# A change to a kernel

A Trainium2 kernel in raw Bass. Each change is traced through the code before it is run; then its result is given, and at the end why.

## The inputs

From the reference program:

~~~python
D_MODEL = 1024
BATCH = 1
SEQ = 512
DEPTH = 1
HG_HEADS = 8
HG_DK = 128
HG_DV = D_MODEL // HG_HEADS
HG_CHUNK = 64
RET_HEADS = 8
RET_DV = D_MODEL // RET_HEADS
RET_DK = RET_DV // 2
RET_CHUNK = 128
ROPE_BASE = 10000.0
EPS = 1e-6
HG_Q = HG_HEADS * HG_DK
HG_V = HG_HEADS * HG_DV
RET_Q = RET_HEADS * RET_DK
RET_V = RET_HEADS * RET_DV
SPLITS = [HG_Q, HG_Q, HG_V, HG_V, RET_Q, RET_Q, RET_V, RET_V, D_MODEL, D_MODEL]
D_IN = sum(SPLITS)
DEPTH_2 = 2
N_A_LAYERS = DEPTH_2 // 2
N_B_LAYERS = DEPTH_2 - N_A_LAYERS
CONV_WIDTH = 31
HEAD_DIM = 64
N_HEADS = D_MODEL // HEAD_DIM
N_KV_HEADS = N_HEADS // 4
GROUP = N_HEADS // N_KV_HEADS
WINDOW = 128
BLOCK = 128
N_BUCKETS = 32
MAX_DISTANCE = 128
D_FF = -(-8 * D_MODEL // (3 * 256)) * 256
NEG_INF = -1e30
_drawn_inputs = setup_inputs
def setup_inputs(seed=0):
    out = dict(first_inputs(seed))
    for name, value in second_inputs(seed + 1).items():
        if name != "x":
            out[name + "_2"] = value
    return out
def setup_inputs(seed=0):
    import zlib
    import numpy as np
    out = dict(_drawn_inputs(seed))
    spreads = {}
    factors = {'norm_g': 3.268,
     'b_ada': 3.12,
     'hg_lb_logits': 7.003,
     'hg_norm_g': 8.0,
     'ret_norm_g': 8.0,
     'conv_b_pw1_2': 3.627,
     'conv_ln_b_2': 3.868,
     'norm_kv_2': 4.274,
     'sinks_2': 8.0}
    for name, (base, spread) in spreads.items():
        noise = np.random.default_rng([zlib.crc32(name.encode()), seed]).standard_normal(out[name].shape)
        drawn = base * np.exp(spread * noise) if base else spread * noise
        out[name] = __import__('jax').numpy.asarray(drawn.astype(out[name].dtype))
    for name, factor in factors.items():
        out[name] = (out[name] * factor).astype(out[name].dtype)
    return out
~~~

## The kernel

This version passes the check below. Parts that the changes do not touch are left out, as marked.

~~~python
from contextlib import ExitStack
import numpy as np
import concourse.bass as bass
from concourse import mybir
F32 = mybir.dt.float32
F32R = mybir.dt.float32r
I32 = mybir.dt.int32
ACT = mybir.ActivationFunctionType
ALU = mybir.AluOpType
AX_X = mybir.AxisListType.X
P = 128
T = 512
D = 1024
KC = D // P
NT = T // P
# ... lines 16 to 34 left out
DVE_CHUNKS = (0, 2, 3, 4)
# ... lines 36 to 44 left out
def tap_schedule():
    stop = {c: SHARED_AT if c == SHARED_CHUNK else TAPS for c in DVE_CHUNKS}
    done, bank, last, order, runs, n = {c: 0 for c in DVE_CHUNKS}, {}, {}, [], [], 0
    free = list(TAP_BANKS)
    for upto in range(1, KC + 1):
        left = sum(stop[c] - done[c] for c in DVE_CHUNKS)
        run = []
        for _ in range(TAP_RUNS[upto - 1] if upto < KC else left):
            new = [c for c in DVE_CHUNKS if c < upto and c not in bank and c not in order]
            if new and free:
                bank[new[0]] = free.pop(0)
                last[new[0]] = -1
            c = min(bank, key=lambda c: last[c])
            run.append((c, done[c], bank[c], done[c] == stop[c] - 1))
            done[c] += 1
            last[c] = n
            n += 1
            if done[c] == stop[c]:
                free.append(bank.pop(c))
                order.append(c)
        runs.append(run)
    return runs, order
TAP_PLAN, TAPS_END = tap_schedule()
FOLD = 4
TAP_SETS = -(-TAPS // FOLD)
GROUP = P // FOLD
SPREAD = (TAP_SETS - 1) * FOLD + T
GLU = PAD + T + 2
# ... lines 73 to 78 stand in the diff
    for layer in range(2):
        if layer == 1:
            sizes += [("kv", 4), ("q", KC), ("w_o", KC)]
        for part, n in enumerate(FF_PARTS):
            sizes += [(f"up{layer}{part}", 2 * n), (f"down{layer}{part}", KC)]
    at, starts = 0, {}
    for name, n in sizes:
        assert n % SLOTS == 0
        starts[name] = at
        at += n // SLOTS
    return starts, at
START, QUADS = phase_starts()
VEC = {}
_at = 0
for _name, _n in (("norm_g", KC), ("b_ada", 3 * KC), ("lb0", KC), ("lb1", KC), ("hg_norm_g", KC),
                  ("ret_norm_g", KC), ("norm_mix", 2 * KC), ("norm_ffn", 2 * KC), ("b_pw1", 2 * KC),
# ... lines 95 to 105 left out
class Steps:
    def __init__(self, eng, sem):
        self.eng, self.sem = eng, sem
        self.base, self.local, self.i, self.per = 0, 0, None, 0
    def enter(self, i, per):
        self.base, self.local, self.i, self.per = self.base + self.local, 0, i, per
    def leave(self, trips):
        assert self.local == self.per, (self.local, self.per)
        self.base, self.local, self.i, self.per = self.base + trips * self.per, 0, None, 0
# ... lines 115 to 121 left out
    def done(self, ins):
        self.mark(ins)
        self.wait()
def program(nc, weights, ada_in, c_in, xT, x_turned, vec_in, sinks_in, rel_in, ret_tab, lvl_in, eye_in, tri_in, hot_in, ident_in, taps_in,
            rel_scratch, outT):
    ctx = ExitStack()
    with ctx:
        def sb(name, shape, dt=F32, where=ctx):
            return where.enter_context(nc.sbuf_tensor(name, shape, dt))
        def sem(name):
            return ctx.enter_context(nc.semaphore(name))
        w_raw = sb("w_raw", [P, SLOTS, D])
        w_hi = sb("w_hi", [P, SLOTS, D], F32R)
        w_lo = sb("w_lo", [P, SLOTS, D], F32R)
        spread_mem = ExitStack()
        spread = sb("spread", [P, PE_CONV, FOLD, SPREAD], where=spread_mem)
        spread_mem.close()
        xa_hi = sb("xa_hi", [P, KC, T], F32R)
        x0_mem = ExitStack()
        x0 = sb("x0", [P, KC, T], where=x0_mem)
        x0_mem.close()
        xa_lo = sb("xa_lo", [P, KC, T], F32R)
        vec = sb("vec", [P, VECS])
        ones = sb("ones", [P, P])
        ident = sb("ident", [P, P])
        eps_col = sb("eps_col", [P, 1])
        mod = sb("mod", [P, 3 * KC])
        conv_gain = sb("conv_gain", [P, KC])
        r_col = sb("r_col", [P, 2, NT])
        sq = sb("sq", [P, 2, T])
        lnv = sb("lnv", [P, T])
        rstd = sb("rstd", [P, T])
        hbuf = sb("hbuf", [P, 4, T])
        sink = sb("sink", [P, AH])
        sink_neg = sb("sink_neg", [P, AH])
        row_min = sb("row_min", [P, 2, NT])
        row_all = sb("row_all", [P, 2, NT])
        row_sum = sb("row_sum", [P, 2, NT])
# ... lines 160 to 166 stand in the diff
        lower = sb("lower", [P, KC], where=first)
        one_minus = sb("one_minus", [P, KC], where=first)
        mix_gain = sb("mix_gain", [P, KC], where=first)
        lbt = sb("lbt", [P, 4, KC], where=first)
        c_col = sb("c_col", [P, 2, KC], where=first)
        gate_sum = sb("gate_sum", [P, 2], where=first)
        ada_mem = ExitStack()
        ada_w = sb("ada_w", [P, ADA_CHUNKS, D], where=ada_mem)
        c_wide = sb("c_wide", [P, 2, D], where=ada_mem)
        ada_mem.close()
        mixed = sb("mixed", [P, KC, T], where=first)
        packed = sb("packed", [P, 2, LEVELS, T // 2], where=first)
        q = sb("q", [P, 2, T], where=first)
        key = sb("key", [P, 2, T], where=first)
        cum = sb("cum", [P, 2, T], where=first)
        forget = sb("forget", [P, 2, T], where=first)
        q_far = sb("q_far", [P, 6, P], where=first)
        k_far = sb("k_far", [P, 3, P], where=first)
        val = sb("val", [P, NT, 2, 2 * P], where=first)
        rqk = sb("rqk", [P, 2, T], where=first)
        gates = sb("gates", [P, 4, T], where=first)
        unit = sb("unit", [P, 2, T], where=first)
# ... lines 189 to 194 stand in the diff
        xb_hi = sb("xb_hi", [P, KC, T], F32R, where=second)
        xb_lo = sb("xb_lo", [P, KC, T], F32R, where=second)
        res = sb("res", [P, KC, T], where=second)
        pack_mem = ExitStack()
        packs = sb("packs", [P, PE_CONV, FOLD * TAP_SETS, GROUP], where=pack_mem)
        pack_mem.close()
        bias = sb("bias", [P, AH, BAND], where=second)
        conv_mem = ExitStack()
        glu = sb("glu", [P, KC, GLU], where=conv_mem)
        tap_table = sb("tap_table", [P, PE_CONV * FOLD * TAP_SETS + GROUP], where=conv_mem)
        hot = sb("hot", [33, REACH + 1], where=conv_mem)
        rel = sb("rel", [33, AH], where=conv_mem)
        rel_rows = sb("rel_rows", [AH, REACH + 1], where=conv_mem)
        conv = sb("conv", [P, KC, T], where=conv_mem)
        conv_mem.close()
        attn_mem = ExitStack()
        kT = sb("kT", [P, 2, T], where=attn_mem)
        vtok = sb("vtok", [P, NT, KVH * HD], where=attn_mem)
        qT = sb("qT", [P, 2, T], where=attn_mem)
        scores = sb("scores", [P, 2, NT, BAND], where=attn_mem)
        pT = sb("pT", [P, 2, 2 * NT - 1, P], where=attn_mem)
        attn_mem.close()
        end_mem = ExitStack()
        y = sb("y", [P, KC, T], where=end_mem)
        end_mem.close()
        second.close()
        gps = ctx.enter_context(nc.psum_tensor("gps", [P, SLOTS, T], F32))
        aps = ctx.enter_context(nc.psum_tensor("aps", [P, 4, T], F32))
        shift_at = [aps[:, 1, 0:P], aps[:, 2, 0:P], aps[:, 3, 0:P], gps[:, 3, 0:P]]
        raw_in = [sem(f"raw_in{j}") for j in range(SLOTS)]
        hi_ready = [sem(f"hi_ready{j}") for j in range(SLOTS)]
        lo_ready = [sem(f"lo_ready{j}") for j in range(SLOTS)]
        tile_done = [sem(f"tile_done{j}") for j in range(SLOTS)]
        evicted = [sem(f"evicted{j}") for j in range(SLOTS)]
        bank_full = [sem(f"bank_full{b}") for b in range(4)]
        taken = [sem(f"taken{b}") for b in range(4)]
        act_own = sem("act_own")
        dve_own = sem("dve_own")
        product = sem("product")
        tap_added = sem("tap_added")
# ... lines 235 to 251 left out
        double_ready = sem("double_ready")
        second_ready = sem("second_ready")
        both_ready = sem("both_ready")
        sum_done = sem("sum_done")
        rstd_ready = sem("rstd_ready")
        h_ready = sem("h_ready")
        xh_ready = sem("xh_ready")
        x_ready = sem("x_ready")
        f_ready = sem("f_ready")
        logf_ready = sem("logf_ready")
        q_sig = sem("q_sig")
        exps_ready = sem("exps_ready")
        decay_ready = sem("decay_ready")
        prep_done = sem("prep_done")
        turn_ready = sem("turn_ready")
        rot_ready = sem("rot_ready")
# ... lines 268 to 273 stand in the diff
        m_hi = sem("m_hi")
        m_lo = sem("m_lo")
        rel_full = sem("rel_full")
        rel_copied = sem("rel_copied")
        rel_out = sem("rel_out")
        bias_in = sem("bias_in")
        res_ready = sem("res_ready")
        sig_ready = sem("sig_ready")
        taps_loaded = sem("taps_loaded")
        pack_ready = sem("pack_ready")
        spread_in = [sem(f"spread_in{m}") for m in range(PE_CONV)]
        conv_full = sem("conv_full")
        conv_copied = sem("conv_copied")
        conv_done = sem("conv_done")
        conv_sum = sem("conv_sum")
        mean_done = sem("mean_done")
# ... lines 290 to 323 left out
        products = [hbuf[:, 0, :], hbuf[:, 1, :], hbuf[:, 2, :], sq[:, 0, :], sq[:, 1, :]]
# ... lines 325 to 330 left out
        for n in range(7):
            SUMS[n] = SUMS.get(n - 1, 0) + (KC if n in (RMS_MIX, RMS_LN) else 1)
            USED[n] = USED.get(n - 1, 0) + (KC - 2 if n - 1 in (RMS_FIRST, RMS_FF0, RMS_ATTN, RMS_FF1) else 0)
# ... lines 334 to 377 left out
            with sp.Fori(START["pw2"] + 1, QUADS) as i:
                for j in range(SLOTS):
                    sp.wait_ge(lo_ready[j], i + 1)
                    load(i, j)
            for c in range(KC):
                sp.wait_ge(y_ready, c + 1)
                sp.dma_start(outT[c * P:(c + 1) * P, :], y[:, c, :]).then_inc(out_done, 16)
            sp.wait_ge(out_done, 16 * KC)
        @block.gpsimd
        def _(pool):
            TT = nc.gpsimd.tensor_tensor
            for j in range(SLOTS):
                pool.sem_inc(lo_ready[j], 1)
            def w_low(I, j):
                pool.wait_ge(hi_ready[j], I + 1)
                TT(w_lo[:, j, :], w_raw[:, j, :], w_hi[:, j, :].bitcast(F32), ALU.subtract).then_inc(lo_ready[j], 1)
# ... lines 394 to 401 stand in the diff
            w_low(START["w_out"], 3)
            with pool.Fori(START["w_out"] + 1, START["pw1"]) as i:
                for j in range(SLOTS):
                    w_low(i, j)
            for j in range(3):
                w_low(START["pw1"], j)
            def tap(i):
                c, k = POOL_TAPS[i]
                pool.wait_ge(product, i + 1)
                if i > 1:
                    pool.wait_ge(tap_added, i - 1)
                if c == SHARED_CHUNK and k == SHARED_AT:
                    pool.wait_ge(conv_done, TAPS_END.index(c) + 1)
                TT(conv[:, c, :], conv[:, c, :], products[(i - 1) % len(products)], ALU.add).then_inc(tap_added, 1)
            def taps(first, last):
                for i in range(max(first, 1), last):
# ... lines 418 to 429 left out
            total = hbuf[:, 3, :]
# ... lines 431 to 440 left out
        def _(act):
            own = Steps(act, act_own)
            def w_high(I, j):
                act.wait_ge(raw_in[j], I * 16 + 16)
                act.wait_ge(tile_done[j], I + 1)
                nc.scalar.copy(w_hi[:, j, :], w_raw[:, j, :]).then_inc(hi_ready[j], 1)
# ... lines 447 to 458 left out
            def rms_finish(n, out=rstd):
                act.wait_ge(sum_done, SUMS[n])
                own.done(nc.scalar.activation(lnv[:], aps[:, 0, :], ACT.Ln, bias=eps_col[:], scale=1.0 / D))
                nc.scalar.activation(out[:], lnv[:], ACT.Exp, scale=-0.5).then_inc(rstd_ready, 1)
# ... lines 463 to 481 left out
            for c in range(KC):
# ... lines 483 to 488 left out
                nc.scalar.activation(xa_hi[:, c, :], hbuf[:, c % 4, :], ACT.Identity, bias=mod[:, c:c + 1]).then_inc(xh_ready, 1)
            with act.Fori(0, PAIRS) as p:
                def at(c):
                    return p * (PAIR_CHUNKS // SLOTS) + (START["pairs"] + c // SLOTS)
                def chunk(c):
                    ahead(at(c), c % SLOTS)
                    return full(at(c), c % SLOTS)
                def bank(u):
                    act.wait_ge(bank_full[u % 4], p * USES[u % 4] + (u // 4 + 1))
                    return aps[:, u % 4, :]
                def decays(e):
                    act.wait_ge(exps_ready, p * 2 + (e + 1))
                    nc.scalar.activation(packed[:], packed[:], ACT.Exp)
                    nc.scalar.activation(hbuf[:, 0, :], hbuf[:, 0, :], ACT.Exp)
                    nc.scalar.activation(hbuf[:, 1, :], cum[:, e, :], ACT.Exp).then_inc(decay_ready, 1)
                def far_scores(e):
                    u = U_LV[e] + 5
                    nc.scalar.copy(at_far[:, 0:3 * P], bank(u)[:, 0:3 * P]).then_inc(taken[u % 4], 1)
# ... lines 507 to 512 stand in the diff
                        if e:
                            uo = U_AV[0][r]
                            act.wait_ge(taken[uo % 4], p * USES[uo % 4] + (uo // 4 + 2))
                        nc.scalar.activation(dst[:], bank(u), ACT.Ln, bias=eps_col[:], scale=1.0 / P)\
                            .then_inc(taken[u % 4], 1)
                    for r, dst in enumerate((lnv, rstd)):
                        u = U_NORM[e][r]
                        act.wait_ge(taken[u % 4], p * USES[u % 4] + (u // 4 + 2))
                        nc.scalar.activation(dst[:], dst[:], ACT.Exp, scale=-0.5).then_inc(hnorm, 1)
                for e in range(2):
                    nc.scalar.activation(forget[:, e, :], chunk(e), ACT.Sigmoid).then_inc(evicted[e], 1)
                act.wait_ge(gates_used, p * 4 + 1)
                for e in range(2):
                    nc.scalar.activation(sq[:, e, :], chunk(2 + e), ACT.Sigmoid).then_inc(q_sig, 1)
                tables()
                act.wait_ge(f_ready, p + 1)
# ... lines 529 to 540 left out
                def values(c, r):
                    for n in range(2):
                        b = gps[:, (c + n) % SLOTS, :]
                        nc.scalar.copy(val[:, 2 * n:2 * n + 2, r, :], b.rearrange("p (t v) -> p t v", t=2))\
                          .then_inc(evicted[(c + n) % SLOTS], 1)
                values(4, 0)
                for n in range(2):
# ... lines 548 to 551 left out
                    nc.scalar.copy(rqk[:, n, :], b).then_inc(evicted[2 + n], 1)
                    act.wait_ge(evicted[2 + n], at(6 + n) + 2)
                    for r in range(0, P, ROT_HALF):
                        o = r ^ ROT_HALF
                        last = nc.scalar.copy(unit[o:o + ROT_HALF, n, :], rqk[r:r + ROT_HALF, n, :])
# ... lines 557 to 594 left out
            for c in range(KC):
                if c in (0, KC - 1):
                    act.wait_ge(mixed_ready, 2 * PAIRS + (0 if c == 0 else 1))
                nc.scalar.copy(xa_hi[:, c, :], mixed[:, c, :]).then_inc(m_hi, 1)
# ... lines 599 to 601 left out
            def residual(phase, n, gain=None, dst=None, double=None, first_ahead=0):
                tables()
                for c in range(KC):
# ... lines 605 to 612 left out
                    if double is not None:
                        square = nc.scalar.activation(hbuf[:, c % 2, :], res[:, c, :], ACT.Square, scale=double(c))
# ... lines 615 to 617 left out
            own.done(nc.scalar.activation(lnv[:], aps[:, 0, :], ACT.Ln, bias=eps_col[:], scale=1.0 / D))
            nc.scalar.activation(rstd[:], lnv[:], ACT.Exp, scale=-0.5)
            nc.scalar.activation(sq[:, 0, :], lnv[:], ACT.Exp, scale=-1.0).then_inc(rstd_ready, 1)
            act.wait_ge(double_ready, 1)
            act.wait_ge(rstd_ready, RMS_FIRST + 1)
            own.done(nc.scalar.activation(lnv[:], sq[:, 1, :], ACT.Ln, bias=eps_col[:], scale=1.0 / D))
            nc.scalar.activation(sq[:, 0, :], lnv[:], ACT.Exp, scale=-0.5).then_inc(second_ready, 1)
# ... lines 625 to 665 left out
            rms_finish(RMS_LN, lnv)
            for c in range(KC):
                act.wait_ge(h_ready, KC + c + 1)
                nc.scalar.activation(conv[:, c, :], hbuf[:, c % 4, :], ACT.Silu, bias=vcol("ln_b", c))
                nc.scalar.activation(xa_hi[:, c, :], hbuf[:, c % 4, :], ACT.Silu, bias=vcol("ln_b", c))\
# ... lines 671 to 674 left out
            def ffn(layer, hidden, n_next, gain=None, dst=None):
                for part, n in enumerate(FF_PARTS):
                    f0 = layer * FF_CHUNKS + sum(FF_PARTS[:part])
                    with act.Fori(0, n // 2) as i:
                        I = i + START[f"up{layer}{part}"]
                        for m in range(2):
# ... lines 681 to 685 left out
                            nc.scalar.copy(hidden[:, bass.ds(i * 2 + m, 1), :], hbuf[:, 2 * m:2 * m + 1, :]).then_inc(ff_hi, 1)
# ... lines 687 to 698 left out
            own.done(nc.scalar.activation(r_col[:, 0, :], aps[:, 2, 0:NT], ACT.Ln, bias=eps_col[:], scale=1.0 / D))
            own.done(nc.scalar.activation(r_col[:, 1, :], r_col[:, 0, :], ACT.Exp, scale=-0.5))
# ... lines 701 to 705 left out
            for t in range(NT):
# ... lines 707 to 709 left out
            def probs_out(c):
                for e in range(2):
                    hh = 2 * c + e
                    act.wait_ge(pt_full, hh + 1)
                    nc.scalar.copy(pT[:, e, 0:4, :], aps[:, 2 * e, :].rearrange("p (n t) -> p n t", t=P))
                    nc.scalar.copy(pT[:, e, 4:7, :], aps[:, 2 * e + 1, 0:3 * P].rearrange("p (n t) -> p n t", t=P))\
                      .then_inc(pt_ready, 1)
            def attention_high(c):
                act.wait_ge(o_full, c + 1)
                nc.scalar.copy(xb_hi[:, c, :], gps[:, c % SLOTS, :]).then_inc(o_hi, 1)
            def attention_exp(c):
                for e in range(2):
                    hh = 2 * c + e
                    for n in range(NT):
                        s = scores[:, e, n, P if n == 0 else 0:BAND]
                        act.wait_ge(min_ready, NT * hh + n + 1)
                        nc.scalar.activation(s, s, ACT.Exp, bias=row_min[:, e, n:n + 1], scale=-1.0,
                                             accum_out=row_sum[:, e, n:n + 1])
                    nc.scalar.activation(sink_exp[:, e, :], row_min[:, e, :], ACT.Exp, bias=sink[:, hh:hh + 1])\
# ... lines 729 to 743 left out
        def _(dve):
# ... lines 745 to 751 left out
                dve.sem_inc(evicted[j], 1)
                dve.sem_inc(taken[j], 1)
            dve.sem_inc(gates_used, 1)
            dve.sem_inc(mixed_ready, 1)
            dve.sem_inc(ff_lo, 2)
            def x_build(src, gain, hi, lo):
                dve.wait_ge(rstd_ready, RMS_LN + 1)
                def h(c):
                    STT(hbuf[:, c % 4, :], src[:, c, :], gain(c), lnv[:], ALU.mult, ALU.mult).then_inc(h_ready, 1)
                for c in range(3):
                    h(c)
                for c in range(KC):
                    dve.wait_ge(xh_ready, KC * X_PW2 + c + 1)
                    TT(lo[:, c, :], src[:, c, :], hi[:, c, :].bitcast(F32), ALU.subtract).then_inc(x_ready, 1)
                    if c + 3 < KC:
                        h(c + 3)
            def gain_low(b, c, gain, hi, lo):
# ... lines 769 to 774 stand in the diff
            own.done(nc.vector.memset(at_near[:], 0.0))
            dve.wait_ge(vec_loaded, 16)
            l0, l1 = (vec[:, VEC[n]:VEC[n] + KC] for n in ("lb0", "lb1"))
            own.done(TT(lbt[:, 2, :], l0, l1, ALU.max))
            TT(lbt[:, 0, :], l0, lbt[:, 2, :], ALU.subtract)
            TT(lbt[:, 1, :], l1, lbt[:, 2, :], ALU.subtract).then_inc(lb_shift, 1)
            own.done(TT(conv_gain[:], vec[:, VEC["final_g"]:VEC["final_g"] + KC], vec[:, VEC["norm_mix"]:VEC["norm_mix"] + KC],
                        ALU.mult))
            dve.wait_ge(c_sig, 1)
            TT(c_col[:, 0, :], vec[:, VEC["c"]:VEC["c"] + KC], c_col[:, 1, :], ALU.mult).then_inc(c_col_ready, 1)
            dve.wait_ge(c_wide_ready, 1)
            own.done(TT(c_wide[:, 0, :], c_wide[:, 0, :], c_wide[:, 1, :], ALU.mult))
            def modulation(c):
                dve.wait_ge(ada_loaded[c], 16)
                col = KC + c
                own.done(nc.vector.tensor_tensor_reduce(
                    ada_w[:, 2 * c, :], ada_w[:, 2 * c, :], c_wide[:, 0, :], op0=ALU.mult, op1=ALU.add, scale=1.0,
# ... lines 792 to 794 left out
            def scaled_input(c):
# ... lines 796 to 800 left out
                STT(hbuf[:, c % 4, :], x0[:, c, :], mix_gain[:, c:c + 1], rstd[:], ALU.mult, ALU.mult).then_inc(h_ready, 1)
            def input_low(c):
                dve.wait_ge(xh_ready, c + 1)
                STT(xa_lo[:, c, :], hbuf[:, c % 4, :], mod[:, c:c + 1], xa_hi[:, c, :].bitcast(F32), ALU.add, ALU.subtract)\
# ... lines 805 to 814 left out
            own.done(nc.vector.tensor_copy(silu_c, c_wide[:, 0, :]))
            dve.wait_ge(lb_exp, 1)
            own.done(TT(lbt[:, 0, :], lbt[:, 2, :], lbt[:, 3, :], ALU.add))
            own.done(nc.vector.reciprocal(lbt[:, 1, :], lbt[:, 0, :]))
            own.done(TT(lower[:], lbt[:, 2, :], lbt[:, 1, :], ALU.mult))
            own.done(TS(one_minus[:], lower[:], -1.0, 1.0, ALU.mult, ALU.add))
            with dve.Fori(0, PAIRS) as p:
# ... lines 822 to 828 left out
                def bank(u):
                    dve.wait_ge(bank_full[u % 4], p * USES[u % 4] + (u // 4 + 1))
                    return aps[:, u % 4, :]
                def was_taken(u):
                    dve.wait_ge(taken[u % 4], p * USES[u % 4] + (u // 4 + 2))
                def exponents(e, inside=None):
                    x = cum[:, e, :]
                    for level in range(LEVELS):
                        if level == 3 and inside is not None:
                            inside()
                        TT(close(packed[:, 0, level, :], level), middle(x, level), left(x, level), ALU.subtract)
                        TT(close(packed[:, 1, level, :], level), right(x, level), middle(x, level), ALU.subtract)
                    TT(hbuf[:, 0, :].rearrange("p (e a s) -> p e a s", e=2, a=2), view(x, P - 1, [[P + 1, 2], [P, 2], [0, P]]),
                       x.rearrange("p (e a s) -> p e a s", e=2, a=2), ALU.subtract).then_inc(exps_ready, 1)
                def decayed(e):
                    dve.wait_ge(decay_ready, p * 2 + (e + 1))
                    qe, ke, grow = q[:, e, :], key[:, e, :], hbuf[:, 1, :]
# ... lines 846 to 853 left out
                    TT(k_far[:, :, :], ke[:, 0:3 * P].rearrange("p (t s) -> p t s", s=P),
                       hbuf[:, 0, 0:3 * P].rearrange("p (t s) -> p t s", s=P), ALU.mult)
                    TT(q_far[:, 1, :], qe[:, 2 * P:3 * P], grow[:, 2 * P:3 * P], ALU.mult)
                    TT(q_far[:, 3, :], qe[:, P:2 * P], grow[:, P:2 * P], ALU.mult)
                    own.done(TT(q_far[:, 5, :], qe[:, 3 * P:], grow[:, 3 * P:], ALU.mult))
                    TS(q_far[:, 0, :], q_far[:, 3, :], grow[:, 2 * P:2 * P + 1], None, ALU.mult)
                    own.done(TS(q_far[:, 4, :], q_far[:, 5, :], grow[:, 2 * P - 1:2 * P], None, ALU.mult))
                    TS(q_far[:, 2, :], q_far[:, 4, :], grow[:, 2 * P:2 * P + 1], None, ALU.mult).then_inc(prep_done, 1)
                def near_levels(e):
                    u = U_LV[e]
                    for n, levels in enumerate(LEVEL_BANKS):
                        b = bank(u + n)
                        dve.sem_inc(passed, 1)
                        for m, level in enumerate(levels):
                            ins = nc.vector.copy_predicated(right(at_near[:], level), close(lvl_mask[:, level, :], level),
                                                            close(b[:, m * T // 2:(m + 1) * T // 2], level))
                            if m < len(levels) - 1:
                                own.done(ins)
# ... lines 872 to 875 left out
                def near_eye(e):
                    u = U_LV[e] + len(LEVEL_BANKS)
                    b = bank(u)
                    dve.sem_inc(passed, 1)
                    nc.vector.copy_predicated(at_near[:].rearrange("p (t s) -> p t s", s=P),
                                              eye_mask[:, None, :].to_broadcast([P, NT, P]),
                                              b.rearrange("p (t s) -> p t s", s=P)).then_inc(taken[u % 4], 1)
                def causal(j):
                    at, n = CAUSAL[j]
                    for e in range(2):
                        b = bank(U_SC[e][j])
# ... lines 887 to 893 left out
                def normalize(e, r, dst):
                    u = U_AV[e][r]
                    dve.wait_ge(hnorm, p * 4 + (2 * e + r + 1))
                    TT(dst, aps[:, u % 4, :], (lnv, rstd)[r][:], ALU.mult).then_inc(taken[u % 4], 1)
                    was_taken(u)
                def z_gate(c, e, r, gain):
                    dve.wait_ge(gate_sig, p * 4 + (2 * r + e + 1))
                    STT(gates[:, 2 * r + e, :], gps[:, c % SLOTS, :], vdyn(gain, p * 2 + e), sq[:, e, :],
                        ALU.mult, ALU.mult).then_inc(evicted[c % SLOTS], 1)
# ... lines 903 to 911 left out
                own.done(TS(key[:], forget[:], -1.0, 1.0, ALU.mult, ALU.add))
# ... lines 913 to 917 left out
                for e in range(2):
                    own.mark(nc.vector.tensor_tensor_scan(cum[:, e, 0:2 * P], reset[:, 0:2 * P], forget[:, e, 0:2 * P],
                                                          0.0, ALU.mult, ALU.add))
                    back = [[-1, 2 * P]]
                    own.mark(nc.vector.tensor_tensor_scan(view(cum[:, e, :], T - 1, back), reset[:, 0:2 * P],
                                                          view(forget[:, e, :], T - 1, back), 0.0, ALU.mult, ALU.add))
                own.wait()
                def branch_column(e):
                    c = GATE_CHUNKS[e]
                    dve.wait_ge(raw_in[c % SLOTS], at(c) * 16 + 16)
                    own.done(nc.vector.tensor_tensor_reduce(
                        hbuf[:, 2:4, :].rearrange("p e t -> p (e t)"), w_raw[:, c % SLOTS, :], silu_c, op0=ALU.mult, op1=ALU.add,
# ... lines 930 to 932 left out
                    TT(mod[:, bass.ds(p * 2 + (2 * KC + e), 1)], gate_sum[:, e:e + 1], vdyn("b_ada", p * 2 + (2 * KC + e)),
                       ALU.add)
                branch_column(0)
                exponents(0)
                branch_column(1)
                for e in range(2):
                    was_evicted(2 + e)
                decayed(0)
                dve.wait_ge(tabs_in, p * 16 + 16)
                for n in range(2):
                    dve.wait_ge(turn_ready, p * 2 + (n + 1))
                    own.mark(TT(unit[:, n, :], unit[:, n, :], gates[:, 2 * n + 1, :], ALU.mult))
                    own.done(TT(rqk[:, n, :], rqk[:, n, :], gates[:, 2 * n, :], ALU.mult))
                    TT(rqk[:, n, :], rqk[:, n, :], unit[:, n, :], ALU.add).then_inc(rot_ready, 1)
                near_levels(0)
                dve.wait_ge(rot_ready, p * 2 + 2)
# ... lines 949 to 957 stand in the diff
                branch_gate(14, 0, 0)
                branch_gate(15, 1, 0)
                normalize(0, 0, unit[:, 0, :])
                normalize(0, 1, unit[:, 1, :])
                dve.wait_ge(gates_used, p * 4 + 3)
                def mix(e):
                    out = mixed[:, bass.ds(p * 2 + e, 1), :].rearrange("p o (a n s) -> p o a n s", n=2, s=P)
                    a, b = (gates[:, 2 * r + e:2 * r + e + 1, :] for r in range(2))
                    TT(out[:, :, :, 0, :], *(g[:, :, 0:2 * P].rearrange("p o (a s) -> p o a s", a=2) for g in (a, b)), ALU.add)
                    back = [[T, 1], [P, 2], [-1, P]]
                    TT(out[:, :, :, 1, :], view(a, 3 * P - 1, back), view(b, 3 * P - 1, back), ALU.add).then_inc(mixed_ready, 1)
                def take_norm(e, r):
                    own.done(TT(gates[:, 2 * r + e, :], gates[:, 2 * r + e, :], unit[:, r, :], ALU.mult))
                take_norm(0, 0)
                z_gate(16, 0, 1, "ret_norm_g")
                near_levels(1)
# ... lines 974 to 976 left out
                z_gate(17, 1, 1, "ret_norm_g")
# ... lines 978 to 990 left out
            for c in range(FIRST_LOW, KC):
                dve.wait_ge(m_hi, c + 1)
                dve.wait_ge(mixed_ready, 2 * PAIRS + 1)
                TT(xa_lo[:, c, :], mixed[:, c, :], xa_hi[:, c, :].bitcast(F32), ALU.subtract).then_inc(m_lo, 1)
# ... lines 995 to 1006 left out
            def residual(phase, n, scale=None, shift=None, build=None, double=False):
                def add_squares(m):
# ... lines 1009 to 1011 left out
                    ins = TT(lnv[:], sq[:, 0, :] if m == 1 else lnv[:], sq[:, m % 2, :], ALU.add)
                    if double:
                        total = hbuf[:, 2, :]
                        ins = TT(total, hbuf[:, 0, :] if m == 1 else total, hbuf[:, m % 2, :], ALU.add)
# ... lines 1016 to 1040 left out
            TT(lnv[:], rstd[:], sq[:, 0, :], ALU.mult).then_inc(both_ready, 1)
# ... lines 1042 to 1045 left out
            def taps(plan):
                for c, k, b, last in plan:
                    src, w, bank = glu[:, c, k:k + T], vcol("w_dw", c + k * KC), aps[:, b, :]
                    if k == 0:
# ... lines 1050 to 1053 left out
                        made_at[c] = own.mark(TS(bank, src, w, vcol("b_dw", c), ALU.mult, ALU.add))
                    else:
                        own.wait(made_at[c])
                        if not last:
                            made_at[c] = own.mark(STT(bank, src, w, bank, ALU.mult, ALU.add))
                        else:
                            STT(conv[:, c, :], src, w, bank, ALU.mult, ALU.add).then_inc(conv_done, 1)
            bank_of = {c: b for run in TAP_PLAN for c, _, b, _ in run}
            def halves_in(c):
                I, j = START["pw1"] + c // 2, 2 * (c % 2)
                TT(conv[:, c, :], full(I, j + 1), lnv[:], ALU.mult).then_inc(evicted[j + 1], 1)
                own.mark(TT(gps[:, j, :], full(I, j), lnv[:], ALU.mult))
# ... lines 1066 to 1092 left out
            def ffn(layer, hidden_hi, hidden_lo, norm, n_next, build=None):
                dve.wait_ge(rstd_ready, norm + 1)
                for part, n in enumerate(FF_PARTS):
                    f0 = layer * FF_CHUNKS + sum(FF_PARTS[:part])
                    with dve.Fori(0, n // 2) as i:
                        I = i + START[f"up{layer}{part}"]
                        for m in range(2):
                            h = hbuf[:, 2 * m, :]
# ... lines 1101 to 1107 left out
                            TT(hidden_lo[:, bass.ds(i * 2 + m, 1), :], hbuf[:, 2 * m:2 * m + 1, :],
                               hidden_hi[:, bass.ds(i * 2 + m, 1), :].bitcast(F32), ALU.subtract).then_inc(ff_lo, 1)
# ... lines 1110 to 1127 left out
            def attention_min(c):
                for e in range(2):
                    hh = 2 * c + e
                    dve.wait_ge(s_full, hh + 1)
                    for n in range(NT):
                        k = slice(P if n == 0 else 0, BAND)
                        o = (n % 2) * BAND
                        nc.vector.tensor_tensor_reduce(
                            scores[:, e, n, k], aps[:, 2 * e + n // 2, o + k.start:o + k.stop], bias[:, hh, k],
                            op0=ALU.add, op1=ALU.min, scale=1.0, scalar=sink_neg[:, hh:hh + 1],
                            accum_out=row_min[:, e, n:n + 1]).then_inc(min_ready, 1)
            def attention_probs(c):
                for e in range(2):
                    hh = 2 * c + e
                    dve.wait_ge(exp_ready, hh + 1)
                    own.done(TT(row_all[:, e, :], row_sum[:, e, :], sink_exp[:, e, :], ALU.add))
                    own.done(nc.vector.reciprocal(row_inv[:, e, :], row_all[:, e, :]))
                    TS(scores[:, e, 0, P:], scores[:, e, 0, P:], row_inv[:, e, 0:1], None, ALU.mult)
                    TT(scores[:, e, 1:, :], scores[:, e, 1:, :], row_inv[:, e, 1:, None].to_broadcast([P, 3, BAND]), ALU.mult)\
                        .then_inc(p_ready, 1)
            def attention_low(c):
                dve.wait_ge(o_hi, c + 1)
                TT(xb_lo[:, c, :], gps[:, c % SLOTS, :], xb_hi[:, c, :].bitcast(F32), ALU.subtract).then_inc(o_lo, 1)
# ... lines 1151 to 1167 left out
        def _(pe):
            mm = nc.tensor.matmul
# ... lines 1170 to 1174 left out
            def dense(I, j, x, blocks=KC, operand=None, part=None):
# ... lines 1176 to 1178 left out
                for k in range(k0, k1):
# ... lines 1180 to 1182 left out
                    mm(gps[:, j, :], w_hi[:, j, w], x[0][:, k, :], start=k == 0, stop=False)
                    mm(gps[:, j, :], w_hi[:, j, w], x[1][:, k, :], start=False, stop=False)
                    last = mm(gps[:, j, :], w_lo[:, j, w], x[0][:, k, :], start=False, stop=k == blocks - 1)
                if k1 == blocks:
                    last.then_inc(tile_done[j], 1)
            def dense_behind(I, j, x, high, low):
                ready(I, j)
                for k in range(KC):
                    high(k)
                    w = slice(k * P, (k + 1) * P)
                    mm(gps[:, j, :], w_hi[:, j, w], x[0][:, k, :], start=k == 0, stop=False)
                    mm(gps[:, j, :], w_lo[:, j, w], x[0][:, k, :], start=False, stop=False)
                for k in range(KC):
                    low(k)
                    last = mm(gps[:, j, :], w_hi[:, j, k * P:(k + 1) * P], x[1][:, k, :], start=False, stop=k == KC - 1)
                last.then_inc(tile_done[j], 1)
            def dense_abreast(I, x, high, low):
                for j in range(SLOTS):
                    ready(I, j)
                for k in range(KC):
                    high(k)
                    w = slice(k * P, (k + 1) * P)
                    for j in range(SLOTS):
                        mm(gps[:, j, :], w_hi[:, j, w], x[0][:, k, :], start=k == 0, stop=False)
                        mm(gps[:, j, :], w_lo[:, j, w], x[0][:, k, :], start=False, stop=False)
                for j in range(SLOTS):
                    for k in range(KC):
                        if j == 0:
                            low(k)
                        last = mm(gps[:, j, :], w_hi[:, j, k * P:(k + 1) * P], x[1][:, k, :], start=False, stop=k == KC - 1)
                    last.then_inc(tile_done[j], 1)
            def dense_tokens(I, j, x):
                ready(I, j)
                ready(I, j + 1)
                for t in range(NT):
                    tok = slice(t * P, (t + 1) * P)
                    out = gps[:, j + t // 2, 2 * (t % 2) * P:2 * (t % 2 + 1) * P]
                    for k in range(KC):
                        w = slice(k * P, (k + 1) * P)
                        wh, wl = w_hi[:, j:j + 2, w], w_lo[:, j:j + 2, w]
                        mm(out, x[0][:, k, tok], wh, start=k == 0, stop=False)
                        mm(out, x[1][:, k, tok], wh, start=False, stop=False)
                        last = mm(out, x[0][:, k, tok], wl, start=False, stop=k == KC - 1)
                last.then_inc(tile_done[j + 1], 1)
            def sum_squares(n, c):
                pe.wait_ge(sq_ready, KC * n + c + 1)
                mm(aps[:, 0, :], ones[:], sq[:, c % 2, :], start=c == 0, stop=c == KC - 1).then_inc(sum_done, 1)
            def sum_running(n, double=False, columns=False):
                pe.wait_ge(sq_used, USED[n] + KC - 2)
                pe.wait_ge(sq_ready, KC * n + KC)
                mm(aps[:, 0, :], ones[:], lnv[:], start=True, stop=False)
                last = mm(aps[:, 0, :], ones[:], sq[:, 1, :], start=False, stop=True)
                if double:
                    mm(aps[:, 1, :], ones[:], hbuf[:, 2, :], start=True, stop=False)
                    last = mm(aps[:, 1, :], ones[:], hbuf[:, 1, :], start=False, stop=True)
                if columns:
                    for t in range(NT):
                        tok = slice(t * P, (t + 1) * P)
                        mm(aps[:, 2, t:t + 1], lnv[:, tok], ones[:, 0:1], start=True, stop=False)
                        last = mm(aps[:, 2, t:t + 1], sq[:, 1, tok], ones[:, 0:1], start=False, stop=True)
# ... lines 1243 to 1249 left out
            def shift(c):
# ... lines 1251 to 1253 left out
                for k in range(KC):
                    last = mm(shift_at[c % len(shift_at)], ada_w[:, 2 * c + 1, k * P:(k + 1) * P], c_col[:, 0, k:k + 1].to_broadcast([P, P]),
# ... lines 1256 to 1274 left out
            def pair(p):
# ... lines 1276 to 1279 left out
                def bank(u):
                    pe.wait_ge(taken[u % 4], p * USES[u % 4] + (u // 4 + 1))
                    return aps[:, u % 4, :]
                def was_taken(u):
                    pe.wait_ge(taken[u % 4], p * USES[u % 4] + (u // 4 + 2))
                def hgrn_levels(e):
                    u = U_LV[e]
                    for n, levels in enumerate(LEVEL_BANKS):
                        if n < 2:
                            pe.wait_ge(prep_done, p * 6 + (3 * e + n + 1))
                        b = bank(u + n)
                        for m, level in enumerate(levels):
                            for a in range(2):
                                tiles = slice(a * P, (a + 1) * P)
                                o = m * T // 2 + a * P
                                last = mm(b[:, o:o + P], packed[:, 0, level, tiles], packed[:, 1, level, tiles],
                                          start=True, stop=True)
                        last.then_inc(bank_full[(u + n) % 4], 1)
                def hgrn_rest(e):
                    u = U_LV[e] + len(LEVEL_BANKS)
                    b = bank(u)
                    for t in range(NT):
                        s = slice(t * P, (t + 1) * P)
                        last = mm(b[:, s], key[:, e, s], q[:, e, s], start=True, stop=True)
                    last.then_inc(bank_full[u % 4], 1)
                    pe.wait_ge(prep_done, p * 6 + (3 * e + 3))
                    b = bank(u + 1)
                    mm(b[:, 0:3 * P], k_far[:, 0, :], q_far[:, 0:3, :].rearrange("p n t -> p (n t)"), start=True, stop=True)\
                        .then_inc(bank_full[(u + 1) % 4], 1)
                    b = bank(u + 2)
                    mm(b[:, 0:2 * P], k_far[:, 2, :], q_far[:, 3:5, :].rearrange("p n t -> p (n t)"), start=True, stop=True)
                    mm(b[:, 2 * P:3 * P], k_far[:, 1, :], q_far[:, 5, :], start=True, stop=True)\
                        .then_inc(bank_full[(u + 2) % 4], 1)
# ... lines 1313 to 1316 left out
                def ret_scores(j):
# ... lines 1318 to 1320 left out
                    for e in range(2):
                        rows = slice(e * RET_DK, (e + 1) * RET_DK)
                        u = U_SC[e][j]
                        out = bank(u)[:, 0:n]
                        if j == 2:
                            out = out.rearrange("p (x s) -> p x s", x=2)
                        mm(out, rqk[rows, 1, s * P:(s + 1) * P], later(rqk[rows, 0, :], j), start=True, stop=True)\
                            .then_inc(bank_full[u % 4], 1)
                def attend(e, r):
# ... lines 1330 to 1336 left out
                    b = bank(u)
# ... lines 1338 to 1342 left out
                    if r == 0:
                        for j in range(NT):
                            s = slice(TURNED[j] * P, (TURNED[j] + 1) * P)
                            mm(b[:, s], values(j), at_near[:, s], start=j == 0, stop=False)
                        for j, (n0, n1) in enumerate(((0, 3), (3, 5), (5, 6))):
                            src = at_far[:, n0 * P:n1 * P]
                            if j == 1:
                                src = src.rearrange("p (x s) -> p x s", x=2)
                            last = mm(later(b, j + 1), values(j), src, start=False, stop=j == 2)
                    else:
                        for j in range(NT):
                            o, n = CAUSAL[j]
                            src = at_r[:, e, o:o + n]
                            if j == 2:
                                src = src.rearrange("p (x s) -> p x s", x=2)
                            last = mm(later(b, j), values(j), src, start=j == 0, stop=j == NT - 1)
# ... lines 1359 to 1366 stand in the diff
                else:
                    for c in range(4):
                        feature(c)
                dense_tokens(at(4), 0, xa)
                feature(6)
                feature(7)
                feature(12)
                hgrn_levels(0)
                dense_tokens(at(10), 2, xa)
                hgrn_rest(0)
                feature(13, 0, 2)
                ret_scores(0)
                ret_scores(1)
                feature(13, 2)
                ret_scores(2)
                ret_scores(3)
# ... lines 1383 to 1419 left out
            mm(aps[0:AH, 3, 0:REACH + 1], rel[:], hot[:], start=True, stop=True).then_inc(rel_full, 1)
            layer_then("pw1", KC // 2, xb, x_wait(X_CONV_IN), lambda: sum_running(RMS_FIRST, double=True))
            def add_to_mean(src, first=False, last=False):
                return mm(aps[:, 1, :], ones[:], src, start=first, stop=last)
            def packed_taps(m):
# ... lines 1425 to 1427 left out
                for q in range(TAP_SETS):
                    for g in range(FOLD):
                        last = mm(gps[g * GROUP:(g + 1) * GROUP, m, :], packs[:, m, g * TAP_SETS + q, :],
                                  spread[:, m, g, q * FOLD:q * FOLD + T], start=q == 0, stop=q == TAP_SETS - 1)
                last.then_inc(conv_full, 1)
            for m in range(PE_CONV):
                packed_taps(m)
                if m == 1:
                    pe.wait_ge(conv_sum, 1)
                    add_to_mean(hbuf[:, 3, :], first=True)
# ... lines 1438 to 1478 left out
            def band_scores(c):
# ... lines 1480 to 1482 left out
                for n in range(NT):
                    k0 = max(n - 1, 0) * P
                    o = (n % 2) * BAND + (P if n == 0 else 0)
                    for e in range(2):
                        rows = slice(e * HD, (e + 1) * HD)
                        last = mm(aps[:, 2 * e + n // 2, o:(n % 2 + 1) * BAND], qT[rows, c % 2, n * P:(n + 1) * P],
                                  kT[rows, c // 4, k0:(n + 1) * P], start=True, stop=True)
                        if n == NT - 1:
                            last.then_inc(s_full, 1)
            def band_probs(c, e):
                pe.wait_ge(p_ready, 2 * c + e + 1)
                for x in range(2 * NT - 1):
# ... lines 1495 to 1498 left out
            def band_values(c):
                pe.wait_ge(pt_ready, 2 * c + 2)
                for n in range(NT):
                    tiles = [(n, 0)] if n == 0 else [(n - 1, 2 * n - 1), (n, 2 * n)]
                    for m, (kb, x) in enumerate(tiles):
                        for e in range(2):
                            g = 2 * (c // 4) + e
                            last = mm(gps[e * HD:(e + 1) * HD, c % SLOTS, n * P:(n + 1) * P], vtok[:, kb, g * HD:(g + 1) * HD],
# ... lines 1507 to 1606 left out
def token_order():
    tiles = np.arange(T).reshape(NT, P)
    return np.concatenate([tiles[0], tiles[2], tiles[1][::-1], tiles[3][::-1]])
def shape_constants():
# ... lines 1611 to 1633 left out
    one = np.ones((P, P), np.float32)
# ... lines 1635 to 1648 left out
def kernel(**inputs):
# ... lines 1650 to 1652 left out
    columns = {
        "norm_g": a["norm_g"], "b_ada": a["b_ada"], "lb0": a["hg_lb_logits"][0], "lb1": a["hg_lb_logits"][1],
        "hg_norm_g": a["hg_norm_g"], "ret_norm_g": a["ret_norm_g"], "norm_mix": a["norm_mix_2"],
# ... lines 1656 to 1674 left out
    aps = {k: nc.dram_tensor(f"{k}_dram", v.shape, mybir.dt.from_np(v.dtype), kind="ExternalInput").ap()
# ... lines 1676 to 1681 left out
~~~

## The check

Each version is built for the chip and then run in the instruction-level simulator with its race detector on. The run must end, and the outputs must be finite and agree with the reference within bounds. A version can fail by a data race, a semaphore race, a deadlock, NaN or inf, wrong values, a read of memory that it has not written, or a refusal by the build. The simulator fills memory that was never written with NaN and refuses most reads of bytes that still belong to an earlier tile.

## Change 1, to the kernel above

~~~diff
--- before.py
+++ after.py
@@ -73,6 +73,7 @@
 XB_PAD = 224
 PAIR_CHUNKS = 20
 GATE_CHUNKS = (8, 9)
+HEAD_LOW_AFTER = {17: ((0, 0),), 18: ((0, 1),), 21: ((1, 0), (1, 1))}
 LOW_ORDER = (3, 4, 5, 6, 7, 12, 10, 11) + tuple(range(13, PAIR_CHUNKS + 3))
 def phase_starts():
     sizes = [("pairs", PAIRS * PAIR_CHUNKS), ("w_out", KC), ("pw1", 2 * KC), ("pw2", KC)]
@@ -160,7 +161,7 @@
         row_inv = sb("row_inv", [P, 2, NT])
         sink_exp = sb("sink_exp", [P, 2, NT])
         first = ExitStack()
-        reset = sb("reset", [P, T], where=first)
+        reset = sb("reset", [P, 2 * P], where=first)
         tri = sb("tri", [P, T + P], where=first)
         lvl_mask = sb("lvl_mask", [P, LEVELS, T // 2], I32, where=first)
         eye_mask = sb("eye_mask", [P, P], I32, where=first)
@@ -189,6 +190,9 @@
         at_near = sb("at_near", [P, T], where=first)
         at_far = sb("at_far", [P, 6 * P], where=first)
         at_r = sb("at_r", [P, 2, 10 * P], where=first)
+        osq_hi = sb("osq_hi", [P, 2, T], F32R, where=first)
+        osq_lo = sb("osq_lo", [P, 2, T], F32R, where=first)
+        ones_r = sb("ones_r", [P, P], F32R, where=first)
         first.close()
         second = ExitStack()
         sb("line_up", [P, XB_PAD], where=second)
@@ -268,6 +272,8 @@
         passed = sem("passed")
         osq_ready = sem("osq_ready")
         hnorm = sem("hnorm")
+        osq_high = sem("osq_high")
+        osq_low = sem("osq_low")
         gate_sig = sem("gate_sig")
         gates_used = sem("gates_used")
         mixed_ready = sem("mixed_ready")
@@ -394,8 +400,13 @@
             for c in range(3):
                 w_low(0, c)
             with pool.Fori(0, PAIRS) as p:
+                def head_low(e, r):
+                    pool.wait_ge(osq_high, p * 4 + (2 * e + r + 1))
+                    TT(osq_lo[:, r, :], hbuf[:, 2 + r, :], osq_hi[:, r, :].bitcast(F32), ALU.subtract).then_inc(osq_low, 1)
                 for c in LOW_ORDER:
                     w_low(p * (PAIR_CHUNKS // SLOTS) + (START["pairs"] + c // SLOTS), c % SLOTS)
+                    for e, r in HEAD_LOW_AFTER.get(c, ()):
+                        head_low(e, r)
             for c in range(FIRST_LOW):
                 pool.wait_ge(m_hi, c + 1)
                 TT(xa_lo[:, c, :], mixed[:, c, :], xa_hi[:, c, :].bitcast(F32), ALU.subtract).then_inc(m_lo, 1)
@@ -507,6 +518,8 @@
                     nc.scalar.copy(at_far[:, 3 * P:], bank(u + 1)[:, 0:3 * P]).then_inc(taken[(u + 1) % 4], 1)
                 def head_square(e, r):
                     nc.scalar.activation(hbuf[:, 2 + r, :], bank(U_AV[e][r]), ACT.Square).then_inc(osq_ready, 1)
+                    act.wait_ge(osq_ready, p * 4 + (2 * e + r + 1))
+                    nc.scalar.copy(osq_hi[:, r, :], hbuf[:, 2 + r, :]).then_inc(osq_high, 1)
                 def head_rstd(e):
                     for r, dst in enumerate((lnv, rstd)):
                         u = U_NORM[e][r]
@@ -769,6 +782,7 @@
                 dve.wait_ge(xh_ready, KC * b + c + 1)
                 STT(lo[:, c, :], res[:, c, :], gain(c), hi[:, c, :].bitcast(F32), ALU.mult, ALU.subtract).then_inc(x_ready, 1)
             nc.vector.memset(ones[:], 1.0)
+            nc.vector.memset(ones_r[:], 1.0)
             nc.vector.memset(eps_col[:], EPS).then_inc(made, 1)
             own.done(nc.vector.memset(reset[:], 1.0))
             own.done(nc.vector.memset(reset[:, :].rearrange("p (t s) -> p t s", s=P)[:, :, 0:1], 0.0))
@@ -949,9 +963,9 @@
                 exponents(1, lambda: near_eye(0))
                 causal(0)
                 causal(1)
-                z_gate(12, 0, 0, "hg_norm_g")
                 causal(2)
                 causal(3)
+                z_gate(12, 0, 0, "hg_norm_g")
                 z_gate(13, 1, 0, "hg_norm_g")
                 bank(U_LV[0] + 6)
                 decayed(1)
@@ -1359,8 +1373,11 @@
                     last.then_inc(bank_full[u % 4], 1)
                 def head_sum(e, r):
                     u = U_NORM[e][r]
-                    pe.wait_ge(osq_ready, p * 4 + (2 * e + r + 1))
-                    mm(bank(u), ones[:], hbuf[:, 2 + r, :], start=True, stop=True).then_inc(bank_full[u % 4], 1)
+                    pe.wait_ge(osq_high, p * 4 + (2 * e + r + 1))
+                    b = bank(u)
+                    mm(b, ones_r[:], osq_hi[:, r, :], start=True, stop=False)
+                    pe.wait_ge(osq_low, p * 4 + (2 * e + r + 1))
+                    mm(b, ones_r[:], osq_lo[:, r, :], start=False, stop=True).then_inc(bank_full[u % 4], 1)
                 if isinstance(p, int):
                     feature(3)
                     pe.wait_ge(consts_in, CONSTS)
~~~

### Trace

1. The diff, hunk by hunk.
 - `HEAD_LOW_AFTER` is a new table of Pool work after chunks 17, 18 and 21.
 - `reset` goes from [P, 512] to [P, 256], which saves 1024 bytes in `first`.
 - `osq_hi` and `osq_lo` [P, 2, T] and `ones_r` [P, P], all F32R, are added at the end of `first`.
 - Semaphores `osq_high` and `osq_low` are added.
 - Pool gains `head_low`, reading `hbuf[:, 2+r]` and `osq_hi`, writing `osq_lo`.
 - ACT `head_square` gains a self wait and a copy into `osq_hi`.
 - DVE gains `memset(ones_r)`, and `z_gate(12)` moves behind `causal(2)` and `causal(3)`.
 - PE `head_sum` becomes two F32R matmuls into one PSUM bank.

2. `reset`. The printed readers are the two scans, both with `reset[:, 0:2 * P]`. The second memset rearranges 256 columns to t=2, s=128, which divides. These readers stay in range.

3. `ones_r`. Its memset stands on DVE between `memset(ones)` and the `eps_col` memset that carries `then_inc(made, 1)`, so it rides the same signal as `ones`. Could `ada_w` or `c_wide` overwrite it? `ada_mem` opens where `mixed` begins; with 16 chunks (index `2 * c + 1`, c to 7) it takes 65536 + 8192 bytes and ends about 85 KB into `first`, while `ones_r` lies past 111 KB. There is no overlap. The Trainium skill does not say whether a memset may carry this dtype; an elementwise engine writing F32R is already seen in `w_hi` and `w_lo`.

4. ACT `head_square`, p = 0, (0,0): Square raises `osq_ready` to 1, the wait asks for 1, the copy raises `osq_high` to 1. For (1,1) in a middle trip p = 2 the wait asks for 2*4+4 = 12, the twelfth increment; the last trip follows the same formula. One engine makes the increments in the order (0,0), (0,1), (1,0), (1,1), if `head_square` is called in that order as before. The self wait orders the same-engine read after write of `hbuf[:, 2+r]`.

5. Pool `head_low` waits for `osq_high` at p*4+(2*e+r+1), reads two SBUF operands and writes SBUF, so PSUM is not touched. Can ACT overwrite `hbuf[:, 2]` or `osq_hi[:, 0]` for e = 1 while e = 0 is being read? PE's second matmul waits for `osq_low`, so its bank increment follows Pool's read. If `attend(1, r)` follows `head_sum(0, r)` on PE, ACT's `bank(U_AV[1][r])` covers both reads. The next pair's `branch_column` on `hbuf[:, 2:4]` follows DVE's `normalize`, which waits for `hnorm`, itself behind the head sums. PE's call order is in lines left out.

6. PE `head_sum`: `start=True, stop=False`, then `start=False, stop=True`, both over the same 512 columns of one bank. The first clears the bits and the second adds, as the Trainium skill's PSUM page describes for an accumulation group. The increment sits on the second matmul. Both operands are F32R. High plus low restores the precision of the square.

7. Deadlock through Pool. `head_low(0, 1)` stands behind `w_low` of chunk 18, which needs `hi_ready` from ACT. If ACT made `w_high(18)` only after `head_rstd(0)`, there would be a cycle: `head_rstd(0)` needs the head sum, which needs `osq_low`. The body of `ahead` is left out. Pool's preloaded `range(3)` and `PAIR_CHUNKS + 3` point to a lead of three: `chunk(14)` makes 17, `chunk(15)` makes 18 and `chunk(18)` makes 21. DVE has `branch_gate(14)` and `branch_gate(15)` before `normalize(0, 0)`, which suits that lead. No cycle is shown.

8. `z_gate(12)` moved. It releases gps slot 0 later. Before `ret_scores(3)` PE issues `feature(13)` on slot 1; neither it nor the score banks need slot 0 again. `causal(2)` and `causal(3)` wait only on score banks in `aps`. The move closes no cycle in the printed lines.

9. Space. Growth is 4096 + 4096 + 512 - 1024 = 7680 bytes per partition, so the sum is made in bytes. Eight PSUM banks split as `gps` SLOTS plus `aps` 4, so SLOTS = 4.
 - `w_raw`, `w_hi`, `w_lo`: 3 * 16384 = 49152. `xa_hi` and `xa_lo`: 32768; `spread` and `x0` lie under them. Sum 81920.
 - `ones` 512, `ident` 512, `eps_col` 4, `mod` 96, `conv_gain` 32, `r_col` 32, `sq` 4096, `lnv` 2048, `rstd` 2048, `hbuf` 8192, `sink` and `sink_neg` 128, four row tiles 128, `sink_exp` 32: 17860. Sum 99780.
 - `vec`: printed names give 112 columns, `w_dw` indexed by `c + k * KC` up to 4+30*8 needs 245, and `final_g`, `c`, `ln_b`, `b_dw` at least 32. At least 389 columns, 1556 bytes. Sum at least 101336.

10. `first` after the change. LEVELS: `far_scores` uses `U_LV[e] + 5` where `hgrn_rest` uses `len(LEVEL_BANKS) + 1`, so there are four banks of at most two levels; a tile of 128 has 7 levels.
 - `reset` 1024, `tri` 2560, `lvl_mask` 7168, `eye_mask` 512, small columns 296: 11560.
 - `mixed` 16384, `packed` 14336, `q`, `key`, `cum`, `forget` 16384, `q_far` 3072, `k_far` 1536, `val` 8192, `rqk` 4096, `gates` 8192, `unit` 4096: 87848.
 - `at_near` 2048, `at_far` 3072, `at_r` 10240: 103208. With the new tiles: 111912.
 - Total at least 101336 + 111912 = 213248 bytes.

11. Against the limit. The Trainium skill's SBUF page gives 224 KiB per partition less 16 KiB of DMA scratch, about 208 KiB = 212992 bytes. The total passes it by at least 256 bytes; padding and further columns add to that. Before the change it was about 205568, which fits. The line that creates `nc` is left out, so a smaller scratch cannot be excluded.

12. Weighing. Synchronisation and accumulation close in the printed lines, with Pool's place in the queue as the riskiest order. The space overrun would come first, at the build and on every schedule. The forecast is a refusal when the tail of `first` is allocated, with doubt because the margin is a few hundred bytes.

Verdict before the run: the build refuses it (chance of passing: 42 in 100).

### Result

The version was refused by the build.

~~~text
AssertionError: ran out of SBUF while allocating tensor osq_lo (dt.float32r[128, 2, 512]); need 4096B, have 4000B (base=225344, top=229344)
  line 1696, in kernel: program(nc, rel_scratch=scratch, outT=outT, **aps)
  line 194, in program: osq_lo = sb("osq_lo", [P, 2, T], F32R, where=first)
  line 131, in sb: return where.enter_context(nc.sbuf_tensor(name, shape, dt))
~~~

## Why change 1 failed

Another version passed the same check. Against the failing version:

~~~diff
--- before.py
+++ after.py
@@ -143,7 +143,8 @@
         x0_mem.close()
         xa_lo = sb("xa_lo", [P, KC, T], F32R)
         vec = sb("vec", [P, VECS])
-        ones = sb("ones", [P, P])
+        ones_r = sb("ones_r", [P, P], F32R)
+        ones = ones_r[:].bitcast(F32)
         ident = sb("ident", [P, P])
         eps_col = sb("eps_col", [P, 1])
         mod = sb("mod", [P, 3 * KC])
@@ -155,11 +156,6 @@
         hbuf = sb("hbuf", [P, 4, T])
         sink = sb("sink", [P, AH])
         sink_neg = sb("sink_neg", [P, AH])
-        row_min = sb("row_min", [P, 2, NT])
-        row_all = sb("row_all", [P, 2, NT])
-        row_sum = sb("row_sum", [P, 2, NT])
-        row_inv = sb("row_inv", [P, 2, NT])
-        sink_exp = sb("sink_exp", [P, 2, NT])
         first = ExitStack()
         reset = sb("reset", [P, 2 * P], where=first)
         tri = sb("tri", [P, T + P], where=first)
@@ -192,7 +188,6 @@
         at_r = sb("at_r", [P, 2, 10 * P], where=first)
         osq_hi = sb("osq_hi", [P, 2, T], F32R, where=first)
         osq_lo = sb("osq_lo", [P, 2, T], F32R, where=first)
-        ones_r = sb("ones_r", [P, P], F32R, where=first)
         first.close()
         second = ExitStack()
         sb("line_up", [P, XB_PAD], where=second)
@@ -217,6 +212,11 @@
         qT = sb("qT", [P, 2, T], where=attn_mem)
         scores = sb("scores", [P, 2, NT, BAND], where=attn_mem)
         pT = sb("pT", [P, 2, 2 * NT - 1, P], where=attn_mem)
+        row_min = sb("row_min", [P, 2, NT], where=attn_mem)
+        row_all = sb("row_all", [P, 2, NT], where=attn_mem)
+        row_sum = sb("row_sum", [P, 2, NT], where=attn_mem)
+        row_inv = sb("row_inv", [P, 2, NT], where=attn_mem)
+        sink_exp = sb("sink_exp", [P, 2, NT], where=attn_mem)
         attn_mem.close()
         end_mem = ExitStack()
         y = sb("y", [P, KC, T], where=end_mem)
@@ -781,8 +781,8 @@
             def gain_low(b, c, gain, hi, lo):
                 dve.wait_ge(xh_ready, KC * b + c + 1)
                 STT(lo[:, c, :], res[:, c, :], gain(c), hi[:, c, :].bitcast(F32), ALU.mult, ALU.subtract).then_inc(x_ready, 1)
-            nc.vector.memset(ones[:], 1.0)
-            nc.vector.memset(ones_r[:], 1.0)
+            own.done(nc.vector.memset(lnv[:, 0:P], 1.0))
+            TT(ones_r[:], lnv[:, 0:P], lnv[:, 0:P], ALU.mult)
             nc.vector.memset(eps_col[:], EPS).then_inc(made, 1)
             own.done(nc.vector.memset(reset[:], 1.0))
             own.done(nc.vector.memset(reset[:, :].rearrange("p (t s) -> p t s", s=P)[:, :, 0:1], 0.0))
~~~

Change 1 appends `osq_hi` (4096 bytes per partition), `osq_lo` (4096) and `ones_r` (512) to the tail of `first`, and only cuts `reset` by 1024: a net growth of 7680 bytes.

The message supplies the limit. At `osq_lo` the allocator stands at 225344 of 229344, so 4000 bytes remain for 4096; it is 96 short, and `ones_r` would have followed, 608 short in all. Without the change, the same tail ends at 225344 - 4096 + 1024 = 222272, leaving 7072 bytes, less than the growth.

The repair cures this by freeing bytes. `ones_r = sb("ones_r", [P, P], F32R)` takes the place of `ones`, which becomes `ones_r[:].bitcast(F32)`, and the separate tile at the end of `first` goes: 512 bytes. The five row tiles of 32 bytes (`row_min` to `sink_exp`) move from permanent storage to `attn_mem`, which reuses bytes that `first` has given back: 160 bytes. Together 672 against 608, so 64 remain by this count.

The rule is the allocator's limit in the message: its top of 229344 is 32 bytes under the 224 KiB (229376) per partition that the Trainium skill's SBUF page gives before it takes off 16 KiB of scratch.

On a chip. The build refuses this version, so no program exists and nothing reaches a chip.

The trace in hindsight. The forecast was right. Steps 9 to 11 decided it, by adding up the tiles in bytes.

The floor of 213248 without `osq_lo` and `ones_r` is 208640. The message's base of 225344 is 16704 higher: likely the 16384 bytes of scratch counted below the tiles, plus 320 bytes of `vec` columns or padding that the trace left open. The floor's excess of 256 is really 608.

The result settles step 11's doubt about a smaller scratch: there was no room. Step 7's lead of three and PE's call order in step 5 rested on left-out lines; the build stopped before them, and before step 3's memset of `ones_r`.

To carry over. When a change adds tiles to a scope that already nearly fills SBUF, add up every live tile in bytes per partition, scratch included, and compare the growth with the spare bytes before tracing the synchronisation.
